# A change to a kernel

A Trainium2 kernel in Tile. Each change is traced through the code before it is run; then its result is given, and at the end why.

## The inputs

From the reference program:

~~~python
D_MODEL = 2048
BATCH = 1
SEQ = 256
DEPTH = 2
CHUNK = 64
N_META = 16
Q_BLOCK = 128
N_MIXERS = 2
RMS_EPS = 1e-6
DA_HEADS = 8
DA_HEAD_DIM = D_MODEL // (2 * DA_HEADS)
DA_V_DIM = 2 * DA_HEAD_DIM
ROPE_THETA = 500000.0
ROPE_DIM = DA_HEAD_DIM // 4
POOL_WINDOWS = (2, 4, 8, 16)
POOL_GROUPS = len(POOL_WINDOWS)
POOL_GROUP_DIM = D_MODEL // POOL_GROUPS
N_ATTN_LAYERS = (DEPTH + 1) // 2
N_POOL_LAYERS = DEPTH // 2
DEPTH_2 = 1
PLE_DIM = 256
NORM_EPS = 1e-6
RW_HEADS = 16
RW_HEAD_DIM = 64
RW_WIDTH = RW_HEADS * RW_HEAD_DIM
RW_DECAY_LORA = 64
RW_A_LORA = 64
RW_GATE_LORA = 160
RW_GN_EPS = 64e-5
RW_COLS = 3 * RW_WIDTH + RW_DECAY_LORA + RW_A_LORA + RW_GATE_LORA
RW_SPLITS = (RW_WIDTH, 2 * RW_WIDTH, 3 * RW_WIDTH, 3 * RW_WIDTH + RW_DECAY_LORA, 3 * RW_WIDTH + RW_DECAY_LORA + RW_A_LORA)
MLA_HEADS = 8
MLA_Q_RANK = 512
MLA_KV_RANK = 512
MLA_NOPE = 128
MLA_ROPE = 64
MLA_V = 128
MLA_COLS = MLA_Q_RANK + MLA_KV_RANK + MLA_ROPE
ROPE_BASE = 10000.0
D_FF = 5632
def setup_inputs(seed=0):
    out = dict(first_inputs(seed))
    for name, value in second_inputs(seed + 1).items():
        if name != "x":
            out[name + "_2"] = value
    return out
def setup_inputs(seed=0):
    import zlib
    import numpy as np
    out = dict(_drawn_inputs(seed))
    spreads = {}
    factors = {'pre_mix_norm_2': 2.904,
     'rw_w2_2': 8.0,
     'rw_k_k_2': 7.636,
     'rw_lnx_w_2': 35.959,
     'rw_lnx_b_2': 36.711,
     'mla_q_norm_2': 8.0,
     'mla_kv_norm_2': 8.0,
     'post_mix_norm_2': 5.35,
     'pre_ffn_norm_2': 4.68,
     'conv_b_2': 4.758,
     'post_ffn_norm_2': 22.845,
     'ple_norm_2': 30.396}
    for name, (base, spread) in spreads.items():
        noise = np.random.default_rng([zlib.crc32(name.encode()), seed]).standard_normal(out[name].shape)
        drawn = base * np.exp(spread * noise) if base else spread * noise
        out[name] = __import__('jax').numpy.asarray(drawn.astype(out[name].dtype))
    for name, factor in factors.items():
        out[name] = (out[name] * factor).astype(out[name].dtype)
    return out
~~~

## The kernel

This version passes the check below. Parts that the changes do not touch are left out, as marked.

~~~python
import heapq
import math
from collections import deque
from contextlib import ExitStack
import numpy as np
import concourse.bass as bass
import concourse.tile as tile
from concourse import mybir
from concourse._compat import with_exitstack
F32 = mybir.dt.float32
F32R = mybir.dt.float32r
I32 = mybir.dt.int32
AF = mybir.ActivationFunctionType
ALU = mybir.AluOpType
AX = mybir.AxisListType
PSUM = bass.MemoryType.PSUM
DRAM = bass.MemoryType.DRAM
D = 2048
KT = 16
S = 256
NM = 16
L1 = S + NM
# ... lines 23 to 27 left out
RC = 32
NCK = S // RC
NEG = -3.0e38
DECAY = math.exp(-0.5)
def rng(a, n):
    return slice(a, a + n)
# ... lines 34 to 55 left out
MU_WD, MU_G, MU_X, MU_R, MU_K, MU_V = 0, 1, 2, 3, 11, 19
# ... lines 57 to 61 left out
class Flow:
# ... lines 63 to 70 left out
    def spawn(self, gen, lane=None, delay=0):
        if lane is None:
            self.push(gen, None, self.now + delay)
            return
        q = self.lanes.setdefault(lane, deque())
        q.append(gen)
        if len(q) == 1:
            self.push(gen, lane, self.now + delay)
    def step(self):
        due, _, gen, lane = heapq.heappop(self.heap)
# ... lines 81 to 92 left out
        to = self.now + n
# ... lines 94 to 97 left out
        for _ in range(100000):
# ... lines 99 to 105 left out
class Weights:
    def __init__(self, nc, dram, raw, hi, lo, ahead, dma_ahead):
# ... lines 108 to 114 left out
        self.done = 0
        self.parts = 1
    def load_to(self, c):
        while self.loaded < min(c, NCHUNK):
# ... lines 119 to 123 left out
    def split_to(self, n):
        while self.done < min(n, NCHUNK):
            c = self.done
            self.load_to(c + 1)
            raw = self.raw.pop(c)
            hi = self.phi.tile([128, CB * 128], F32R, tag="hi", name=f"hi{c}")
            lo = self.plo.tile([128, CB * 128], F32R, tag="lo", name=f"lo{c}")
            w = CB * 128 // self.parts
            for i in range(self.parts):
                s = rng(i * w, w)
                self.nc.scalar.activation(hi[:, s], raw[:, s], AF.Copy)
                self.nc.vector.tensor_tensor(lo[:, s], raw[:, s], hi[:, s].bitcast(F32), ALU.subtract)
            self.hi[c], self.lo[c] = hi, lo
            self.done += 1
    def next(self, spec):
# ... lines 139 to 141 left out
        if b == 0:
            self.hi.pop(c - 1, None)
            self.lo.pop(c - 1, None)
            self.split_to(max(c + self.ahead, c + 1))
            self.load_to(min(c + self.dma_ahead, self.done + 3))
            self.ahead = min(self.ahead + 1, self.most)
        s = rng(b * 128, 128)
        return self.hi[c][:, s], self.lo[c][:, s]
class Acc:
    def __init__(self, ps):
# ... lines 152 to 158 stand in the diff
    ctx.enter_context(tc.manual_schedule())
    def pool(name, bufs=1, space=None, stack=ctx):
        if space is None:
            return stack.enter_context(tc.tile_pool(name=name, bufs=bufs))
        return stack.enter_context(tc.tile_pool(name=name, bufs=bufs, space=space))
    cp = pool("cp")
# ... lines 165 to 170 left out
    stp = pool("stp", 1, PSUM)
    sp = pool("sp", 2)
    W = Weights(nc, wdram, praw, phi, plo, 5, 9)
    F = Flow()
    cst = cp.tile([128, NCS], F32, name="cst")
    vec = cp.tile([128, NV], F32, name="vec")
# ... lines 177 to 180 left out
    for i in range(8):
        nc.sync.dma_start(h[:, rng(2 * i, 2), :], h0[:, rng(2 * i, 2), :])
        W.load_to(min(i + 1, 4))
# ... lines 184 to 188 left out
    def V(name, i=0, n=1):
        return vec[:, rng(VEC[name] + i, n)]
    ident = C("ident", 128)
    ones = C("ones", 128)
# ... lines 193 to 198 stand in the diff
        if len(ring) == 3:
            F.until(lambda: ring[0].free)
            ring.popleft()
        a = Acc(accp.tile([128, 512], F32, tag="acc", name="acc"))
        ring.append(a)
        return a
    def bg_tile(lane=0):
        return bgp[lane].tile([128, 512], F32, tag="bg", name="bg")
    def hi_of(hi, src, scale=1.0):
        nc.scalar.activation(hi, src, AF.Copy, scale=scale)
    def lo_of(lo, src, hi, scale=None):
        if scale is None:
            nc.vector.tensor_tensor(lo, src, hi.bitcast(F32), ALU.subtract)
        else:
            nc.vector.scalar_tensor_tensor(lo, src, scale, hi.bitcast(F32), ALU.mult, ALU.subtract)
    def triple(ps, spec, xh, xl, first, last):
        wh, wl = W.next(spec)
        nc.tensor.matmul(ps, lhsT=wh, rhs=xh, start=first, stop=False)
        nc.tensor.matmul(ps, lhsT=wh, rhs=xl, start=False, stop=False)
        nc.tensor.matmul(ps, lhsT=wl, rhs=xh, start=False, stop=last)
        F.tick(3)
    def mtile(spec, xs, n):
        a = acc_tile()
        ks = len(xs)
        for k in range(ks):
            triple(a.ps[:, :n], spec(k), xs[k][0], xs[k][1], k == 0, k == ks - 1)
        return a
    def mgroup(tiles, pre=None, lead=0, then=None):
        accs = [acc_tile() if i < 3 else Acc(bg_tile((i - 3) // 2)) for i in range(len(tiles))]
        ks = len(tiles[0][1])
        if lead:
            W.ahead = 2
        for k in range(lead):
            pre(k)
        for k in range(ks):
            if lead and k < ks - 2:
                W.ahead = 2
            if pre and k + lead < ks:
                pre(k + lead)
                if then and k + lead == ks - 1:
                    then()
            for a, (spec, xs, n) in zip(accs, tiles):
                triple(a.ps[:, :n], spec(k), xs[k][0], xs[k][1], k == 0, k == ks - 1)
        return accs
    def xlist(t, n, o=0):
        return [(t[:, 0, k, rng(o, n)], t[:, 1, k, rng(o, n)]) for k in range(t.shape[2])]
    class Squares:
        def __init__(self, T, name):
            self.T = T
            self.acc = sp.tile([128, L1], F32, tag=name, name=name, bufs=1)
            self.tail = None
            self.n = 0
        def add(self, src, last=False):
            T = self.T
            if self.n == 0:
                nc.scalar.activation(self.acc[:, :T], src, AF.Square)
            else:
                t = sp.tile([128, L1], F32, tag="tmp", name="sq", bufs=4)
                nc.scalar.activation(t[:, :T], src, AF.Square)
                if last:
                    self.tail = t
# ... lines 260 to 302 stand in the diff
    def into_x(y, rb, hs, T, gain, sq, res=None, keep=None):
        ts = {}
# ... lines 305 to 311 stand in the diff
            if y is not None:
                nc.vector.tensor_tensor(hs[:, k, :], hs[:, k, :], ts.pop(k), ALU.add)
            hi_of(X[:, 0, k, :T], hs[:, k, :], V(gain, k) if gain else 1.0)
            if sq is not None:
                sq.add(hs[:, k, :], k == KT - 1)
            if keep is not None and k % 2:
                nc.sync.dma_start(keep[:, rng(k - 1, 2), :], hs[:, rng(k - 1, 2), :])
        def rest(k):
# ... lines 320 to 325 stand in the diff
                    state[i] += 1
        return run
    def out_proj(name, xs, T, room, gain, ready, group):
        sq = Squares(T, "sqacc")
        def ev(a, m):
            if m < KT - 1:
                yield 5
            sq.add(a.ps[:, :T], m == KT - 1)
            nc.scalar.activation(y[:, m, :], a.ps[:, :T], AF.Copy, scale=V(gain, m))
            a.free = True
        accs = mgroup([(wspec(name, m), xs, T) for m in range(group)], lambda k: F.until(lambda: ready(k)))
        y = room()
        for m in range(KT):
            F.spawn(ev(accs[m] if m < group else mtile(wspec(name, m), xs, T), m))
        F.drain()
        return y, sq
# ... lines 342 to 347 left out
    sq0 = Squares(L1, "sqacc")
    rb0 = Box()
# ... lines 350 to 367 left out
        lps = stp.tile([128, 512], F32, tag="st", name="lps")
# ... lines 369 to 378 left out
        rope_rows.done = True
    rope_rows.done = False
# ... lines 381 to 386 left out
    def attn_head(hd, q, k, v, res):
        vn = ap2.tile([128, 3, 256], F32, tag="vn", name="vn", bufs=1)
# ... lines 389 to 395 left out
        st = ap2.tile([128, 3, 4], F32, tag="ast", name="ast")
# ... lines 397 to 404 left out
        for i in range(2):
# ... lines 406 to 416 left out
            for j in range(3):
                n = QT[j][1]
                nc.scalar.activation(e[:n, rng(SO[j], QK[j])], s[:n, rng(SO[j], QK[j])], AF.Exp,
                                     bias=mx[:n, rng(j, 1)], scale=SCALE1, accum_out=st[:n, j, rng(i, 1)])
# ... lines 421 to 497 left out
    def aspec(kind, hd, i):
        base = {"q": 0, "k": D, "v": 2 * D, "g": 3 * D}[kind] + hd * 256 + i * 128
        return wspec("attn_w_in", 0, base + PERM_INV if kind in "qk" else rng(base, 128))
# ... lines 501 to 503 left out
    def attn_evict(kind, hd, i, a):
# ... lines 505 to 508 left out
        if kind in "qk":
# ... lines 510 to 516 left out
            a.free = True
            nc.gpsimd.tensor_tensor(z[0:48], z[0:48], w[0:48], ALU.add)
            t[tag] = z
        elif kind == "v":
            if i == 0:
                t["v"] = ap2.tile([128, 2, L1], F32, tag="v", name="v", bufs=1)
            nc.vector.tensor_tensor(t["v"][:, i, :], a.ps[:, :L1], rb0.v, ALU.mult)
            a.free = True
            if i == 1:
                yield 24
                F.spawn(attn_head(hd, (t["q0"], t["q1"]), (t["k0"], t["k1"]), t["v"], res), 0)
        else:
            z = ap2.tile([128, L1], F32, tag="gz", name="gz", bufs=1)
            nc.vector.tensor_tensor(z, a.ps[:, :L1], rb0.v, ALU.mult)
            a.free = True
            yield 12
            th = ap2.tile([128, L1], F32, tag="gt", name="gt", bufs=1)
            nc.scalar.activation(th, z, AF.Tanh, scale=0.5)
# ... lines 535 to 538 left out
            while hd not in res:
                yield 6
            nc.gpsimd.tensor_tensor(sg, res[hd][:, i, :], sg, ALU.mult)
            yield 16
            hi_of(AO[:, 0, 2 * hd + i, :], sg)
            yield 16
            lo_of(AO[:, 1, 2 * hd + i, :], sg, AO[:, 0, 2 * hd + i, :])
            ao_done.add(2 * hd + i)
    order = []
    for hd in range(H1):
        order += [("q", hd, 0), ("q", hd, 1), ("k", hd, 0), ("k", hd, 1), ("v", hd, 0), ("v", hd, 1)]
        if 2 <= hd <= 5:
            order += [("g", hd - 2, 0), ("g", hd - 2, 1)]
# ... lines 552 to 566 stand in the diff
        F.spawn(attn_evict(*o, mtile(aspec(*o), xs0, L1)))
    def room0():
        at.close()
# ... lines 570 to 576 stand in the diff
    xsg = xlist(X, S, NM)
# ... lines 578 to 584 stand in the diff
    po_p = pool("po_p", 1, None, b1)
    PO = po_p.tile([128, 2, KT, S], F32R, name="PO")
    pl = ExitStack()
    pp = pool("pp", 2, None, pl)
    psc = pp.tile([128, 16], F32, tag="psc", name="psc", bufs=1)
    nc.vector.tensor_scalar(psc, V("pscale", 0, 16), 0.5, None, ALU.mult)
    po_done = set()
    def evict_u(a, gi, i, mix):
# ... lines 593 to 595 left out
        nc.vector.tensor_tensor(u, a.ps[:, :L1], rb1.v, ALU.mult)
        a.free = True
        x = u
        s, n = 1, L1
        while s < w:
# ... lines 601 to 611 left out
    def evict_pg(a, i, sgs):
        yield 5
        z = pp.tile([128, S], F32, tag="pz", name="pz")
        nc.vector.tensor_tensor(z, a.ps[:, :S], rb1.v[:, NM:], ALU.mult)
        a.free = True
        yield 12
        th = pp.tile([128, S], F32, tag="pth", name="pth")
        nc.scalar.activation(th, z, AF.Tanh, scale=0.5)
# ... lines 620 to 623 left out
    def evict_po(a, m, sgs):
# ... lines 625 to 629 left out
        a.free = True
# ... lines 631 to 635 left out
    def u_tiles(gi):
        mixes[gi] = pp.tile([128, 2, 4, S], F32R, tag="mix", name="mix")
        for i in range(4):
            m = 4 * gi + i
            a = accs[i] if gi == 0 else mtile(*utiles[m])
            F.spawn(evict_u(a, gi, i, mixes[gi]), 2 if gi == 0 else None)
    def g_tiles(gi):
        gates[gi] = {}
        for i in range(4):
            m = 4 * gi + i
            F.spawn(evict_pg(accs[4 + m] if m < 3 else mtile(*gtiles[m]), i, gates[gi]),
                    3 if gi == 0 else None)
    def o_tiles(gi):
        xm = xlist(mixes.pop(gi), S)
        for i in range(4):
            F.spawn(evict_po(mtile(
# ... lines 652 to 659 left out
        if gi < 3:
            g_tiles(gi + 1)
    def room1():
        pl.close()
# ... lines 664 to 670 stand in the diff
        nc.sync.dma_start(out, hx)
        b1.close()
        h_ctx.close()
        return W.plan
# ... lines 675 to 677 left out
    d_y = dp.tile([2, 8, 128, S], F32, name="d_y")
# ... lines 679 to 682 left out
    xs2 = xlist(X, S)
    sq2 = Squares(S, "sqacc2")
    rb2 = Box()
    def win(cols):
        return wspec("w_in_2", 0, cols)
    t2cols = np.concatenate([np.arange(4384, 4416), np.arange(3328, 3360), np.arange(4416, 4448), -np.ones(32, np.int64)])
# ... lines 689 to 695 stand in the diff
    h_ctx.close()
    b2 = ExitStack()
    bp = pool("bp", 1, None, b2)
    omu = bp.tile([128, 27], F32, name="omu")
    nc.vector.tensor_scalar(omu, V("mu", 0, 27), -1.0, 1.0, ALU.mult, ALU.add)
    hw0 = bp.tile([128, 8], F32, name="hw0")
    nc.gpsimd.tensor_scalar(hw0, V("w0", 0, 8), 0.5, None, ALU.mult)
    ha0 = bp.tile([128, 8], F32, name="ha0")
    nc.gpsimd.tensor_scalar(ha0, V("a0", 0, 8), 0.5, None, ALU.mult)
# ... lines 705 to 708 left out
    waX = bp.tile([128, 2, 1, S], F32R, name="waX")
    cosT = bp.tile([128, S], F32, name="cosT")
    sinT = bp.tile([128, S], F32, name="sinT")
    kA = bp.tile([128, S], F32, name="kA")
    kB = bp.tile([128, S], F32, name="kB")
    bones = C("bones", 128)
    shp = pool("shp", 1, None, b2)
    def rope_tables(zk):
# ... lines 717 to 719 left out
        nc.sync.dma_start(pi, positions.to_broadcast([128, S]))
# ... lines 721 to 724 left out
        for dst, off in ((sinT, 0.0), (cosT, 0.25)):
# ... lines 726 to 736 left out
            nc.scalar.activation(dst, r, AF.Sin)
        yield 24
        nc.vector.tensor_scalar(sinT, sinT, C("sgn", 1), None, ALU.mult)
        nc.gpsimd.memset(kA, 0.0)
        nc.gpsimd.memset(kB, 0.0)
# ... lines 742 to 746 left out
        for b in (0, 64):
            nc.vector.tensor_tensor(kA[b : b + 32], u0[b : b + 32], u1[b : b + 32], ALU.add)
            nc.vector.tensor_copy(kB[b + 32 : b + 64], kA[b : b + 32])
    def cs(ap):
        return ap.rearrange("p (c i) -> p c i", i=RC)
    def shift(a, mi, dst, t, zb=None):
        if zb is None:
            zb = t["zb"][t["zn"] % 3]
            t["zn"] += 1
        nc.vector.tensor_tensor(zb[:, 1:], a.ps[:, :S], rb2, ALU.mult)
        a.free = True
        yield 10
        x = t["sp"].tile([128, S], F32, tag="zt", name="zt", bufs=2)
        nc.scalar.activation(x, zb[:, 1:], AF.Copy, scale=omu[:, rng(mi, 1)])
        yield 14
        p, q = zb[:, :S], x
        if len(dst.shape) == 3:
            p, q = cs(p), cs(q)
        nc.vector.scalar_tensor_tensor(dst, p, V("mu", mi), q, ALU.mult, ALU.add)
    sl_ctx = ExitStack()
    sl = pool("sl", 1, None, sl_ctx)
    rec = {}
    def open_scan(b):
        for n, shape in (
            ("ar", [128, 4, NCK, 64]), ("gm", [128, 4, NCK, 64]), ("kb", [128, NCK, 4, 64]),
            ("uv", [128, NCK, 4, 64]), ("pc", [128, 4, NCK]),
# ... lines 773 to 779 stand in the diff
        t["cb"] = t["sp"].tile([128, NCK, 48], F32, name="cb")
        nc.gpsimd.memset(t["cb"][:, :, 0:16], 0.0)
        t["pb"] = []
        for i in range(2):
            pb = t["sp"].tile([128, NCK, RC + 1], F32, name=f"pb{i}")
# ... lines 785 to 787 left out
        for i in range(3):
            zb = t["sp"].tile([128, S + 1], F32, name=f"zb{i}")
            nc.gpsimd.memset(zb[:, 0:1], 0.0)
            t["zb"].append(zb)
# ... lines 792 to 798 stand in the diff
        cb, pb = t["cb"], t["pb"][p % 2]
        nc.vector.tensor_scalar(ca[:, :, 16:], ca[:, :, 16:], 1.0, None, ALU.add)
        sq = tmp("sq", bufs=1)
        nc.scalar.activation(sq, k, AF.Square, scale=V("kk", p))
        kk0, b0, k2, rka = (tmp(n) for n in ("kk0", "b0", "k2", "rka"))
# ... lines 804 to 806 left out
        rkb = tmp("rkb", [128, 128], 1)
# ... lines 808 to 811 left out
        x, y_ = ca, cb
# ... lines 813 to 818 left out
        ps = bg_tile(1)
        nc.tensor.matmul(ps[:, 0:S], lhsT=rkb, rhs=rka, start=True, stop=True)
        nc.tensor.matmul(ps[0:2, rng(S, S)], lhsT=bones[:, 0:128:64], rhs=sq, start=True, stop=True)
        yield 12
        nc.scalar.activation(pb[:, :, 1:], x[:, :, 16:], AF.Exp, scale=-0.5 * DECAY)
        pinv = cs(tmp("rka"))
        nc.scalar.activation(pinv, x[:, :, 16:], AF.Exp, scale=0.5 * DECAY)
        ss = tmp("sq", bufs=1)[0:2]
        nc.scalar.activation(ss, ps[0:2, rng(S, S)], AF.Copy)
        bv = tmp("bv", bufs=1)
        nc.vector.tensor_tensor(cs(bv), cs(ps[:, 0:S]), vt[:, :, 64:96], ALU.mult)
# ... lines 830 to 835 left out
        box.v = (kk0, b0, k2, pinv, pb)
    def gram(p, b, r, vt, box):
# ... lines 838 to 852 left out
        ps = bg_tile()
# ... lines 854 to 871 left out
        for half in range(2):
# ... lines 873 to 876 left out
            pv = ps.rearrange("p (c f) -> p c f", c=4)
            cc = rng(half * 4, 4)
# ... lines 879 to 883 left out
    def solve(b):
# ... lines 885 to 888 left out
        HR = RC // 2
        m = sl.tile([128, RC, RC], F32, tag="yn", name="m")
        s = sl.tile([128, RC], F32, tag="ssv", name="ssv")
        T = sl.tile([128, HR, RC], F32, tag="tts", name="tts")
# ... lines 893 to 970 left out
                St = sl.tile([128, 4, 64], F32, tag="S", name="S", bufs=2)
# ... lines 972 to 981 left out
    def post(b, lane):
# ... lines 983 to 987 left out
        def bc(a):
            return a.rearrange("p (g o) -> p g o", o=1).to_broadcast([128, 16, 64])
        nc.vector.tensor_reduce(mean, yn, AX.X, ALU.add)
        nc.vector.tensor_scalar(mean, mean, 1.0 / 64, None, ALU.mult)
        yield 4
        nc.gpsimd.tensor_tensor(yn, yn, bc(mean), ALU.subtract)
# ... lines 994 to 997 left out
        nc.vector.tensor_reduce(var, sqt, AX.X, ALU.add)
# ... lines 999 to 1002 left out
        nc.gpsimd.tensor_tensor(yn, yn, bc(rs), ALU.mult)
        yield 70
        for q in range(4):
# ... lines 1006 to 1008 left out
            ps = bg_tile(lane)
            for k in range(2):
                nc.tensor.transpose(ps[:, rng(k * 128, 128)],
                                    t["yn"][:, k, q].rearrange("p h v -> p (h v)"), ident)
            yield 10
            yo = sl.tile([128, S], F32, tag="yo", name="yo", bufs=2)
            nc.vector.tensor_scalar(yo, ps[:, :S], V("lnw", p), V("lnb", p), ALU.mult, ALU.add)
            yield 18
            nc.gpsimd.tensor_tensor(yo, yo, bv, ALU.add)
            yield 12
            nc.sync.dma_start(d_y[0, p], yo)
        t["done"] = True
    TOP = np.concatenate([np.arange(64), -np.ones(64, np.int64)])
    BOT = np.concatenate([-np.ones(64, np.int64), np.arange(64)])
    def pair_in(p, b, begun=()):
        t = rec[b]
        sp_ = t["sp"]
        def ev(a, mi, dst):
# ... lines 1027 to 1039 stand in the diff
        k = sp_.tile([128, S], F32, tag="zk", name="zk", bufs=2)
        vt = sp_.tile([128, NCK, 96], F32, tag="zv", name="zv", bufs=2)
# ... lines 1042 to 1057 stand in the diff
                yield _
            t["begun"].add(p)
        F.spawn(prelim(p, b, r, k, vt, ca, ta_, box), 5)
        F.spawn(run(), 0)
    def gate(i):
        def ev(a):
            yield 5
            z = shp.tile([128, S], F32, tag="gz", name="gz2", bufs=2)
            nc.vector.tensor_tensor(z, a.ps[:, :S], rb2, ALU.mult)
            a.free = True
            yield 12
            nc.scalar.activation(z, z, AF.Tanh, scale=0.5)
            yield 16
            nc.sync.dma_start(d_g[i], z)
        F.spawn(ev(mtile(win(rng(4448 + i * 128, 128)), xs2, S)))
    gates = deque(range(32))
    def fill_until(cond, keep=0):
        while not cond():
            if len(gates) > keep:
                gate(gates.popleft())
            else:
                F.until(cond)
    W.parts = 2
    open_batch(0)
    rec["wa"] = False
    zkr = sl.tile([128, S + 1], F32, tag="tts", name="zkr")
    nc.gpsimd.memset(zkr[:, 0:1], 0.0)
    def first_tiles(i, a):
        mi = (MU_WD, MU_G, MU_X)[i]
        z = shp.tile([128, S], F32, tag="zs", name="z0", bufs=3)
        yield 1
        for _ in shift(a, mi, z, rec[0], zkr if i == 2 else None):
            yield _
        yield 12
        if i == 0:
            nc.scalar.activation(z[0:64], z[0:64], AF.Tanh)
# ... lines 1094 to 1105 left out
        if i == 2:
            for _ in rope_tables(zkr[:, 1:]):
                yield _
    for i in range(3):
        F.spawn(first_tiles(i, accs[i]))
    for p in range(4):
        pair_in(p, 0, accs[3:6] if p == 0 else ())
    def scan(b):
        for f in (solve, chain):
            for _ in f(b):
                yield _
        F.spawn(post(b, 1 - b), 5 if b == 0 else 0)
    F.spawn(scan(0), 0)
    fill_until(lambda: rec[0]["closed"], 6)
# ... lines 1120 to 1122 left out
    F.spawn(scan(1), 0)
    if upto == "scan":
# ... lines 1125 to 1127 left out
        nc.sync.dma_start(out, d_y[0])
        return W.plan
    fill_until(lambda: rec[1]["closed"], 6)
    ml_ctx = ExitStack()
    ml = pool("ml", 1, None, ml_ctx)
    cX = []
    rbl = [Box(), Box()]
    def ev_c(a, t, i, gn, sq, j):
        yield 5
        z = shp.tile([128, S], F32, tag="zs", name="cz", bufs=3)
        nc.vector.tensor_tensor(z, a.ps[:, :S], rb2, ALU.mult)
# ... lines 1139 to 1150 stand in the diff
        cX.append(t)
        sq = Squares(S, ("sqacc", "sqacc2")[j])
        for i in range(4):
# ... lines 1154 to 1204 stand in the diff
            while rb.v is None:
                yield 4
            t = ml.tile([128, S], F32, tag=tag, name=tag, bufs=1)
            nc.vector.tensor_tensor(t, a.ps[:, :S], rb.v, ALU.mult)
            a.free = True
            box.v = t
        def ev_pe(a, box):
            yield 5
            while rbl[0].v is None:
                yield 4
            pe = ml.tile([128, S], F32, tag="pe", name="pe", bufs=2)
            t = sp.tile([128, L1], F32, tag="tmp", name="pet", bufs=4)[:, :S]
            nc.vector.tensor_tensor(pe, a.ps[:, :S], rbl[0].v, ALU.mult)
            a.free = True
            nc.vector.tensor_tensor(t[0:64], pe[64:128], sinT[64:128], ALU.mult)
            nc.vector.tensor_tensor(t[64:128], pe[0:64], sinT[0:64], ALU.mult)
            nc.gpsimd.tensor_tensor(pe, pe, cosT, ALU.mult)
# ... lines 1222 to 1245 stand in the diff
        gate(gates.popleft())
    F.drain()
    W.parts = 1
    ml_ctx.close()
# ... lines 1250 to 1255 left out
    for i in range(2):
        t = br.tile([128, 8, S], F32, tag=f"yF{i}", name=f"yF{i}")
        for p in range(0, 8, 2):
            nc.gpsimd.dma_start(t[:, p : p + 2, :], d_y[i, p : p + 2].rearrange("k p t -> p k t"))
# ... lines 1260 to 1269 left out
    xg = xlist(gX, S)
    GB = np.concatenate([-np.ones(32, np.int64), np.arange(128, 160), -np.ones(64, np.int64)])
    y_done = set()
    def ev_yg(a, p):
# ... lines 1274 to 1276 left out
        a.free = True
# ... lines 1278 to 1281 left out
    for p in range(8):
        cc = rng(p * 128, 128)
        F.spawn(ev_yg(mtile(lambda k: ("rw_g2_2", rng(0, 128) if k == 0 else GB, cc), xg, S), p))
# ... lines 1285 to 1289 left out
    F.spawn(split_mla(), delay=30)
    for i in range(4):
        nc.gpsimd.dma_start(h[:, rng(4 * i, 4), :], d_h[:, rng(4 * i, 4), :])
    mixed = set()
    def ev_br(a, j, m, g):
        yield 5
        if j == 0:
            nc.vector.scalar_tensor_tensor(mA[:, m, :], g, 1.0, a.ps[:, :S], ALU.add, ALU.mult)
            a.free = True
# ... lines 1299 to 1302 left out
        a.free = True
# ... lines 1304 to 1308 left out
        hi_of(X[:, 0, m, :S], t, 0.5)
        yield 16
        lo_of(X[:, 1, m, :S], t, X[:, 0, m, :S], 0.5)
        mixed.add(m)
    for j, name in enumerate(("w_branch_rw_2", "w_branch_mla_2")):
        xb = xlist(yX[j], S)
        if j == 0:
            accs = mgroup([(wspec(name, m), xb, S) for m in range(4)], lambda k: F.until(lambda: k in y_done))
        for m in range(KT):
            a = accs[m] if j == 0 and m < 4 else mtile(wspec(name, m), xb, S)
# ... lines 1319 to 1325 stand in the diff
        br_ctx.close()
        return W.plan
    sq3 = Squares(S, "sqacc2")
    rb3 = Box()
    def up_spec(j, half):
        return wspec("w_up_2", half * NF + j)
# ... lines 1332 to 1338 stand in the diff
    ff = ExitStack()
    fy = pool("fy", 1, None, ff)
    y = fy.tile([128, KT, S], F32, name="y3")
    f2 = ExitStack()
# ... lines 1343 to 1347 left out
    nc.gpsimd.dma_start(pf, pT)
# ... lines 1349 to 1354 left out
    F.spawn(split_p())
# ... lines 1356 to 1361 left out
    gated, fdone = {}, set()
    cvec = fp.tile([128, 4 * 88], F32, name="cvec")
    nc.sync.dma_start(cvec, vecs[:, NV:])
    def ev_up(a, j, half):
# ... lines 1366 to 1368 left out
        nc.vector.tensor_tensor(xb[:, 2:], a.ps[:, :S], rb3, ALU.mult)
        a.free = True
        yield 5
        t = fp.tile([128, S], F32, tag=f"ft{half}", name=f"ft{half}", bufs=3)
        nc.scalar.activation(t, xb[:, 2:], AF.Identity, bias=cvec[:, rng(264 + m, 1)], scale=cvec[:, rng(176 + m, 1)])
# ... lines 1374 to 1391 left out
        while j not in gated:
# ... lines 1393 to 1400 left out
    xf = xlist(fX, S)
    sq = Squares(S, "sqacc")
    def ev_down(a, m, half):
        if half == 0:
            yield 5
            nc.scalar.activation(y[:, m, :], a.ps[:, :S], AF.Copy)
            a.free = True
# ... lines 1408 to 1411 left out
        a.free = True
        if m < KT - 1:
            yield 4
        sq.add(y[:, m, :], m == KT - 1)
        nc.scalar.activation(y[:, m, :], y[:, m, :], AF.Copy, scale=V("postffn", m))
    for half in range(2):
        for j in range(half * HF, (half + 1) * HF):
            for v in range(2):
                i = 2 * j + v
                if i < G:
                    F.spawn(ev_up(accs[i], j, v), delay=14 * i)
                else:
                    F.spawn(ev_up(mtile(*ups[i]), j, v))
        def dspec(m):
            return lambda k: ("w_down_2", rng((half * HF + k) * 128, 128), rng(m * 128, 128))
        accs2 = mgroup([(dspec(m), xf, S) for m in range(4)], lambda k: F.until(lambda: half * HF + k in fdone))
        for m in range(KT):
            F.spawn(ev_down(accs2[m] if m < 4 else mtile(dspec(m), xf, S), m, half))
    F.drain()
    f2.close()
    ep = pool("ep", 1, None, ff)
    ep2 = pool("ep2", 1, None, ff)
# ... lines 1434 to 1440 stand in the diff
        a.free = True
    for m in range(KT):
        F.spawn(ev_e(mtile(wspec("w_ple_2", m), xe, S), m))
    F.until(lambda: rb.v is not None)
    y4 = ep.tile([128, KT, S], F32, name="y4")
    sq = Squares(S, "sqacc")
    def ev_p(a, m):
# ... lines 1448 to 1451 left out
        nc.scalar.activation(t, a.ps[:, :S], AF.Tanh, scale=0.5)
        a.free = True
        yield 0 if last else 10
        nc.vector.scalar_tensor_tensor(y4[:, m, :], t, 1.0, e[:, m, :], ALU.add, ALU.mult)
        yield 0 if last else 4
# ... lines 1457 to 1467 stand in the diff
        eng.tensor_tensor(y4[:, k, :], y4[:, k, :], rb.rearrange("p (o t) -> p o t", o=1).to_broadcast([128, 2, S]), ALU.mult)
        eng.tensor_tensor(h[:, k, :], h[:, k, :], y4[:, k, :], ALU.add)
        nc.sync.dma_start(out[:, k, :], h[:, k, :])
    ff.close()
    return W.plan
# ... lines 1473 to 1477 left out
def constants():
# ... lines 1479 to 1481 left out
    put("ident", np.eye(128, dtype=np.float32))
    put("ones", np.ones((128, 128), np.float32))
# ... lines 1484 to 1487 left out
    cc = np.ones((128, L1), np.float32)
    cc[0:16] = cos
    cc[32:48] = cos
    put("cos", cc)
# ... lines 1492 to 1509 left out
    for i, (name, rows, cols) in enumerate(plan):
# ... lines 1511 to 1546 left out
def host_inputs(x):
    tok = np.concatenate([x["meta_tokens"], x["x"][0]], axis=0)
    pt = x["p_2"][0, 0]
# ... lines 1550 to 1576 left out
~~~

## The check

Each version is built for the chip and then run in the instruction-level simulator with its race detector on. The run must end, and the outputs must be finite and agree with the reference within bounds. A version can fail by a data race, a semaphore race, a deadlock, NaN or inf, wrong values, a read of memory that it has not written, or a refusal by the build. The simulator fills memory that was never written with NaN and refuses most reads of bytes that still belong to an earlier tile. Tile gives a tile its slot at its first write; tiles of one tag take their slots in the order in which the code first writes them, while other ready work may be reordered; a deadlock over slots is found when the kernel is built.

## Change 1, to the kernel above

~~~diff
--- before.py
+++ after.py
@@ -152,7 +152,7 @@
         self.ps = ps
         self.free = False
 class Box:
-    v = None
+    v = ps = None
 @with_exitstack
 def trunk_kernel(ctx, tc, out, wdram, vecs, consts, h0, pT, positions, upto=None):
     nc = tc.nc
@@ -193,6 +193,10 @@
     gX = cp.tile([128, 2, 2, S], F32R, name="gX")
     mhalf = cp.tile([128, 4], F32, name="mhalf")
     nc.gpsimd.memset(mhalf, -0.5)
+    over = {}
+    for n in (D, 512):
+        over[n] = cp.tile([128, 1], F32, name=f"over{n}")
+        nc.gpsimd.memset(over[n], 1.0 / n)
     X = xp.tile([128, 2, KT, L1], F32R, name="X")
     ring = deque()
     def acc_tile():
@@ -260,43 +264,37 @@
                 else:
                     nc.gpsimd.tensor_tensor(self.acc[:, :T], self.acc[:, :T], t[:, :T], ALU.add)
             self.n += 1
-    def rstd(box, sq, scale, eps, name, p=sp, waits=(0, 0, 0, 0)):
+    def rstd(box, sq, D_, eps, name, p=sp, waits=(0, 0, 0)):
         T = sq.T
         n = 68 if T == L1 else 128
         nt = T // n
         st = stp.tile([128, 512], F32, tag="st", name="st")
-        for j in range(nt):
-            nc.tensor.matmul(st[:n, rng(j, 1)], lhsT=sq.acc[:, rng(j * n, n)], rhs=ones[:, 0:1],
-                             start=True, stop=sq.tail is None)
-            if sq.tail is not None:
-                nc.tensor.matmul(st[:n, rng(j, 1)], lhsT=sq.tail[:, rng(j * n, n)], rhs=ones[:, 0:1],
-                                 start=False, stop=True)
+        for i, src in enumerate((sq.acc, sq.tail)):
+            for j in range(nt):
+                nc.tensor.matmul(st[:n, rng(i * nt + j, 1)], lhsT=src[:, rng(j * n, n)], rhs=over[D_],
+                                 start=True, stop=True)
         yield waits[0]
         m = sp.tile([128, 4], F32, tag="rs_m", name="rs_m")
-        nc.vector.tensor_scalar(m[:n, :nt], st[:n, :nt], scale, eps, ALU.mult, ALU.add)
+        nc.vector.tensor_copy(m[:n, :nt], st[:n, :nt])
+        nc.vector.scalar_tensor_tensor(m[:n, :nt], st[:n, rng(nt, nt)], eps, m[:n, :nt], ALU.add, ALU.add)
         r = sp.tile([128, 4], F32, tag="rs_r", name="rs_r")
         nc.gpsimd.tensor_tensor(r[:n, :nt], m[:n, :nt], mhalf[:n, :nt], ALU.pow)
         yield waits[1]
-        dg = sp.tile([128, L1], F32, tag="tmp", name="rs_d", bufs=4)
-        nc.vector.tensor_tensor(
-            dg[:n, :T].rearrange("p (j i) -> p j i", j=nt),
-            ident[:n, :n].rearrange("p (o i) -> p o i", o=1).to_broadcast([n, nt, n]),
-            r[:n, :nt].rearrange("p (j o) -> p j o", o=1).to_broadcast([n, nt, n]),
-            ALU.mult,
-        )
+        bc = stp.tile([128, 512], F32, tag="st", name="st_b")
+        for j in range(nt):
+            nc.tensor.matmul(bc[:, rng(j * n, n)], lhsT=r[:n, rng(j, 1)].to_broadcast([n, 128]),
+                             rhs=ident[:n, :n], start=True, stop=True)
         yield waits[2]
-        bc = stp.tile([128, 512], F32, tag="st", name="st_b")
-        nc.tensor.matmul(bc[:, :T], lhsT=ones[:n, :], rhs=dg[:n, :T], start=True, stop=True)
-        yield waits[3]
         rb = p.tile([128, T], F32, tag=name, name=name, bufs=1)
         nc.scalar.activation(rb, bc[:, :T], AF.Copy)
+        box.ps = bc[:, :T]
         box.v = rb
-    EASY = (10, 20, 8, 8)
-    def rstd_now(sq, scale, eps, name, p=sp):
+    EASY = (16, 22, 10)
+    def rstd_now(sq, D_, eps, name, p=sp):
         b = Box()
-        for _ in rstd(b, sq, scale, eps, name, p):
+        for _ in rstd(b, sq, D_, eps, name, p):
             pass
-        return b.v
+        return b
     def wspec(name, m, cols=None):
         c = rng(m * 128, 128) if cols is None else cols
         return lambda k: (name, rng(k * 128, 128), c)
@@ -305,7 +303,8 @@
         def product(k):
             if y is not None and k < KT:
                 ts[k] = res.tile([128, T], F32, tag="res", name="res", bufs=3)
-                (nc.gpsimd if k % 2 else nc.vector).tensor_tensor(ts[k], y[:, k, :], rb, ALU.mult)
+                eng, r = (nc.gpsimd, rb.v) if k % 2 else (nc.vector, rb.v if k else rb.ps)
+                eng.tensor_tensor(ts[k], y[:, k, :], r, ALU.mult)
         def add(k):
             if k >= KT:
                 return
@@ -320,6 +319,10 @@
             lo_of(X[:, 1, k, :T], hs[:, k, :], X[:, 0, k, :T], V(gain, k) if gain else None)
         state = [0, 0, 0]
         def run(k):
+            if state[0] == 0:
+                product(0)
+                add(0)
+                state[:2] = [1, 1]
             for i, (f, ahead) in enumerate(((product, 3), (add, 1), (rest, 0))):
                 while state[i] <= min(k + ahead, KT - 1):
                     f(state[i])
@@ -552,15 +555,17 @@
     for hd in range(4, 8):
         order += [("g", hd, 0), ("g", hd, 1)]
     def after0():
-        for _ in rstd(rb0, sq0, 1.0 / D, 1e-6, "rb", waits=EASY):
+        for _ in rstd(rb0, sq0, D, 1e-6, "rb", waits=EASY):
             yield _
         yield 8
         rope_rows()
         F.spawn(lam())
     xs0 = xlist(X, L1)
     G = 6
-    accs = mgroup([(aspec(*o), xs0, L1) for o in order[:G]],
-                  into_x(None, None, h, L1, "pre0", sq0), 3, lambda: F.spawn(after0()))
+    pre0 = into_x(None, None, h, L1, "pre0", sq0)
+    pre0(0)
+    W.split_to(1)
+    accs = mgroup([(aspec(*o), xs0, L1) for o in order[:G]], pre0, 2, lambda: F.spawn(after0()))
     for o, a in zip(order, accs):
         F.spawn(attn_evict(*o, a))
     for o in order[G:]:
@@ -570,7 +575,7 @@
         return pool("y_p", 1, None, b1).tile([128, KT, L1], F32, name="y")
     y, sq = out_proj("attn_w_out", xlist(AO, L1), L1, room0, "post0", lambda k: k in ao_done, 3)
     rp_ = pool("rp0", 1, None, b1)
-    rb = rstd_now(sq, 1.0 / D, 1e-6, "rb")
+    rb = rstd_now(sq, D, 1e-6, "rb")
     sq1 = Squares(L1, "sqacc2")
     rb1 = Box()
     xsu = xlist(X, L1)
@@ -578,7 +583,7 @@
     utiles = [(wspec("pool_w_in", i), xsu, L1) for i in range(16)]
     gtiles = [(wspec("pool_w_in", 16 + i), xsg, S) for i in range(16)]
     accs = mgroup(utiles[:4] + gtiles[:3], into_x(y, rb, h, L1, "pre1", sq1, rp_), 3,
-                  lambda: F.spawn(rstd(rb1, sq1, 1.0 / D, 1e-6, "rb2", waits=EASY)))
+                  lambda: F.spawn(rstd(rb1, sq1, D, 1e-6, "rb2", waits=EASY)))
     F.until(lambda: rb1.v is not None)
     b1.close()
     b1 = ExitStack()
@@ -664,7 +669,7 @@
         return pool("y_p1", 1, None, b1).tile([128, KT, S], F32, name="y1")
     y, sq = out_proj("pool_w_out", xlist(PO, S), S, room1, "post1", lambda k: k in po_done, 4)
     rp_ = pool("rp1", 1, None, b1)
-    rb = rstd_now(sq, 1.0 / D, 1e-6, "rb")
+    rb = rstd_now(sq, D, 1e-6, "rb")
     hx = h[:, :, NM:]
     if upto == "b1":
         into_x(y, rb, hx, S, None, None, rp_)(KT)
@@ -689,7 +694,7 @@
     accs = mgroup([(win(c), xs2, S) for c in (rng(3072, 128), rng(3200, 128), t2cols, rng(0, 128),
                                               rng(1024, 128), rng(2048, 128))],
                   into_x(y, rb, hx, S, "premix", sq2, rp_, d_h), 3,
-                  lambda: F.spawn(rstd(rb2, sq2, 1.0 / D, 1e-6, "rb2", waits=EASY)))
+                  lambda: F.spawn(rstd(rb2, sq2, D, 1e-6, "rb2", waits=EASY)))
     F.until(lambda: rb2.v is not None)
     rb2 = rb2.v
     b1.close()
@@ -773,7 +778,7 @@
         ):
             rec[b][n] = sl.tile(shape, F32, tag=n, name=f"{n}{b}")
     def open_batch(b):
-        t = {"ready": set(), "begun": set(), "closed": False, "done": False}
+        t = {"ready": dict.fromkeys(range(4 * b, 4 * b + 4), 0), "begun": set(), "closed": False, "done": False}
         rec[b] = t
         t["ctx"] = ExitStack()
         t["sp"] = pool(f"scp{b}", 1, None, t["ctx"])
@@ -792,7 +797,7 @@
     def prelim(p, b, r, k, vt, ca, ta, box):
         t = rec[b]
         sp_ = t["sp"]
-        while p not in t["ready"]:
+        while t["ready"][p] < 5:
             yield 6
         def tmp(n, shape=None, bufs=2):
             return sp_.tile(shape or [128, S], F32, tag=n, name=n, bufs=bufs)
@@ -1027,13 +1032,14 @@
             yield 5
             for _ in shift(a, mi, dst, t):
                 yield _
-        def ev_tanh(a, dst, src, bias):
+            yield 12
+            t["ready"][p] += 1
+        def ev_tanh(a, dst, view, bias):
             yield 5
-            nc.scalar.activation(dst, src, AF.Tanh, bias=bias, scale=0.5)
+            nc.scalar.activation(dst, view(a.ps[:, :S]), AF.Tanh, bias=bias, scale=0.5)
             a.free = True
-            if dst is ta_:
-                yield 12
-                t["ready"].add(p)
+            yield 12
+            t["ready"][p] += 1
         if p % 4 >= 2:
             fill_until(lambda: (p - 2) in t["begun"], 6)
         r = sp_.tile([128, S], F32, tag="zr", name="zr", bufs=2)
@@ -1042,16 +1048,23 @@
         ca = sp_.tile([128, NCK, 48], F32, tag="ca", name="ca", bufs=2)
         ta_ = sp_.tile([128, S], F32, tag="ta", name="ta", bufs=2)
         nc.gpsimd.memset(ca[:, :, 0:16], 0.0)
-        for i, (mi, dst) in enumerate(((MU_R, r), (MU_K, k), (MU_V, vt[:, :, 64:96]))):
+        def tile(i, mi, dst):
             a = begun[i] if begun else mtile(win(rng(i * 1024 + p * 128, 128)), xs2, S)
             F.spawn(ev(a, mi + p, dst), delay=28 if begun and i else 0)
-        xw = xlist(waX, S)
-        cc = rng(p * 128, 128)
-        fill_until(lambda: rec["wa"])
-        a = mtile(lambda k: ("rw_w2_2", TOP, cc), xw, S)
-        F.spawn(ev_tanh(a, ca[:, :, 16:], cs(a.ps[:, :S]), hw0[:, rng(p, 1)]))
-        a = mtile(lambda k: ("rw_a2_2", BOT, cc), xw, S)
-        F.spawn(ev_tanh(a, ta_, a.ps[:, :S], ha0[:, rng(p, 1)]))
+        def lora(name, rows, dst, *args):
+            fill_until(lambda: rec["wa"])
+            a = mtile(lambda k: (name, rows, rng(p * 128, 128)), xlist(waX, S), S)
+            F.spawn(ev_tanh(a, dst, *args))
+        tile(0, MU_R, r)
+        if begun:
+            tile(1, MU_K, k)
+            tile(2, MU_V, vt[:, :, 64:96])
+        lora("rw_w2_2", TOP, ca[:, :, 16:], cs, hw0[:, rng(p, 1)])
+        if not begun:
+            tile(1, MU_K, k)
+        lora("rw_a2_2", BOT, ta_, lambda a: a, ha0[:, rng(p, 1)])
+        if not begun:
+            tile(2, MU_V, vt[:, :, 64:96])
         box = Box()
         def run():
             for _ in gram(p, b, r, vt, box):
@@ -1139,12 +1152,12 @@
         a.free = True
         yield 12
         hi_of(t[:, 0, i, :], z, V(gn, i))
-        sq.add(z)
+        sq.add(z, i == 3)
         yield 16
         lo_of(t[:, 1, i, :], z, t[:, 0, i, :], V(gn, i))
         if i == 3:
             yield 10
-            for _ in rstd(rbl[j], sq, 1.0 / 512, 1e-6, f"rbl{j}", ml, EASY):
+            for _ in rstd(rbl[j], sq, 512, 1e-6, f"rbl{j}", ml, EASY):
                 yield _
     for j, (c0, gn) in enumerate(((3360, "qn"), (3872, "kvn"))):
         t = ml.tile([128, 2, 4, S], F32R, name=f"cX{j}")
@@ -1154,51 +1167,69 @@
             F.spawn(ev_c(mtile(win(rng(c0 + i * 128, 128)), xs2, S), t, i, gn, sq, j))
     xq, xkv = xlist(cX[0], S), xlist(cX[1], S)
     SCALE2 = 192 ** -0.5
-    begun = {-2, -1}
-    def mla_head(hd, q, pe, kpe, k, v):
-        ps = bg_tile(1)
-        for o, qo, n in ((0, 0, 128), (128, 128, 256)):
-            nc.tensor.matmul(ps[:, rng(o, n)], lhsT=q[:, rng(qo, 128)], rhs=k[:, :n], start=True, stop=False)
-            nc.tensor.matmul(ps[:, rng(o, n)], lhsT=pe[:, rng(qo, 128)], rhs=kpe[:, :n], start=False, stop=True)
+    begun = {-1}
+    def mla_heads(j, q, pe, k, v):
+        two = range(2)
+        part = ((0, 0, 128), (128, 128, 256))
+        ps = [bg_tile(1) for i in two]
+        for i in two:
+            for o, qo, n in part:
+                nc.tensor.matmul(ps[i][:, rng(o, n)], lhsT=q[i][:, rng(qo, 128)], rhs=k[i][:, :n],
+                                 start=True, stop=False)
+                nc.tensor.matmul(ps[i][:, rng(o, n)], lhsT=pe[:, rng(qo, 128)], rhs=(kA, kB)[i][:, :n],
+                                 start=False, stop=True)
+        yield 14
+        st = ml.tile([128, 2, 4], F32, tag="mst", name="mst")
+        e = ml.tile([128, 2, 384], F32, tag="me", name="me")
+        for i in two:
+            nc.vector.memset(ps[i][0:64, rng(64, 64)], NEG)
+            nc.vector.memset(ps[i][0:64, rng(128 + 192, 64)], NEG)
+            for u, (o, _, n) in enumerate(part):
+                nc.vector.tensor_reduce(st[:, i, rng(u, 1)], ps[i][:, rng(o, n)], AX.X, ALU.max)
+        nc.vector.tensor_scalar(st[:, :, 0:2], st[:, :, 0:2], -SCALE2, None, ALU.mult)
+        yield 16
+        for i in two:
+            for u, (o, _, n) in enumerate(part):
+                nc.scalar.activation(e[:, i, rng(o, n)], ps[i][:, rng(o, n)], AF.Exp, bias=st[:, i, rng(u, 1)],
+                                     scale=SCALE2, accum_out=st[:, i, rng(2 + u, 1)])
+        yield 16
         pv = bg_tile(1)
-        for i in range(2):
-            nc.tensor.transpose(pv[:, rng(i * 128, 128)], v[:, rng(i * 128, 128)], ident)
-        begun.add(hd)
-        yield 12
-        nc.vector.memset(ps[0:64, rng(64, 64)], NEG)
-        nc.vector.memset(ps[0:64, rng(128 + 192, 64)], NEG)
-        st = ml.tile([128, 4], F32, tag="mst", name="mst")
-        e = ml.tile([128, 384], F32, tag="me", name="me")
-        for i, (o, n) in enumerate(((0, 128), (128, 256))):
-            nc.vector.tensor_reduce(st[:, rng(i, 1)], ps[:, rng(o, n)], AX.X, ALU.max)
-        nc.vector.tensor_scalar(st[:, 0:2], st[:, 0:2], -SCALE2, None, ALU.mult)
+        for i in two:
+            for u in two:
+                nc.tensor.transpose(pv[:, rng(i * 256 + u * 128, 128)], v[i][:, rng(u * 128, 128)], ident)
+        begun.add(j)
+        nc.vector.reciprocal(st[:, :, 2:4], st[:, :, 2:4])
+        for i in two:
+            for u, (o, _, n) in enumerate(part):
+                nc.vector.tensor_scalar(e[:, i, rng(o, n)], e[:, i, rng(o, n)], st[:, i, rng(2 + u, 1)], None,
+                                        ALU.mult)
         yield 8
-        for i, (o, n) in enumerate(((0, 128), (128, 256))):
-            nc.scalar.activation(e[:, rng(o, n)], ps[:, rng(o, n)], AF.Exp, bias=st[:, rng(i, 1)],
-                                 scale=SCALE2, accum_out=st[:, rng(2 + i, 1)])
-        vn = ml.tile([128, S], F32, tag="mvn", name="mvn")
-        nc.scalar.activation(vn, pv[:, :S], AF.Copy)
+        vn = ml.tile([128, 512], F32, tag="mvn", name="mvn")
+        nc.scalar.activation(vn, pv, AF.Copy)
+        yield 22
+        pT = ml.tile([128, 2, 384], F32, tag="mpT", name="mpT")
+        pt = [bg_tile(1) for i in two]
+        for i in two:
+            for u in range(3):
+                nc.tensor.transpose(pt[i][:, rng(u * 128, 128)], e[:, i, rng(u * 128, 128)], ident)
+        yield 8
+        nc.scalar.activation(pT[:, 0, :], pt[0][:, :384], AF.Copy)
+        nc.vector.tensor_copy(pT[:, 1, :], pt[1][:, :384])
         yield 20
-        nc.vector.reciprocal(st[:, 2:4], st[:, 2:4])
-        for i, (o, n) in enumerate(((0, 128), (128, 256))):
-            nc.vector.tensor_scalar(e[:, rng(o, n)], e[:, rng(o, n)], st[:, rng(2 + i, 1)], None, ALU.mult)
-        yield 24
-        pt = bg_tile(1)
-        for i in range(3):
-            nc.tensor.transpose(pt[:, rng(i * 128, 128)], e[:, rng(i * 128, 128)], ident)
-        yield 6
-        pT = ml.tile([128, 384], F32, tag="mpT", name="mpT")
-        nc.scalar.activation(pT, pt[:, :384], AF.Copy)
-        yield 24
         po = bg_tile(1)
-        nc.tensor.matmul(po[:, 0:128], lhsT=vn[:, 0:128], rhs=pT[:, 0:128], start=True, stop=True)
-        nc.tensor.matmul(po[:, rng(128, 128)], lhsT=vn[:, 0:128], rhs=pT[:, rng(128, 128)], start=True, stop=False)
-        nc.tensor.matmul(po[:, rng(128, 128)], lhsT=vn[:, rng(128, 128)], rhs=pT[:, rng(256, 128)], start=False, stop=True)
+        for i in two:
+            a, b = i * 256, i * 256 + 128
+            nc.tensor.matmul(po[:, rng(a, 128)], lhsT=vn[:, rng(a, 128)], rhs=pT[:, i, 0:128], start=True, stop=True)
+            nc.tensor.matmul(po[:, rng(b, 128)], lhsT=vn[:, rng(a, 128)], rhs=pT[:, i, rng(128, 128)],
+                             start=True, stop=False)
+            nc.tensor.matmul(po[:, rng(b, 128)], lhsT=vn[:, rng(b, 128)], rhs=pT[:, i, rng(256, 128)],
+                             start=False, stop=True)
         yield 8
-        yo = ml.tile([128, S], F32, tag="myo", name="myo", bufs=1)
-        nc.vector.tensor_copy(yo, po[:, :S])
-        yield 6
-        nc.sync.dma_start(d_y[1, hd], yo)
+        yo = ml.tile([128, 512], F32, tag="myo", name="myo")
+        nc.vector.tensor_copy(yo, po)
+        yield 14
+        for i in two:
+            nc.sync.dma_start(d_y[1, 2 * j + i], yo[:, rng(i * 256, 256)])
     def mla_pair(j):
         def ev(a, box, tag, rb):
             yield 5
@@ -1222,24 +1253,24 @@
             nc.gpsimd.tensor_tensor(pe, pe, t, ALU.add)
             yield 16
             box.v = pe
-        def start(hd, bs, kpe):
+        def start(bs):
             while any(b.v is None for b in bs):
                 yield 4
-            yield 8
-            q, pe, k, v = (b.v for b in bs)
-            F.spawn(mla_head(hd, q, pe, kpe, k, v), 1)
+            yield 12
+            v = [b.v for b in bs]
+            F.spawn(mla_heads(j, v[1::3], v[0], v[2::3], v[3::3]), 1)
         hds = (2 * j, 2 * j + 1)
         b = np.arange(32)
         pcols = np.concatenate([hd * 192 + o + b for o in (128, 160) for hd in hds])
-        bpe = Box()
-        F.spawn(ev_pe(mtile(wspec("mla_w_q_up_2", 0, pcols), xq, S), bpe))
+        fill_until(lambda: j - 1 in begun, 3)
+        bs = [Box() for i in range(7)]
+        F.spawn(ev_pe(mtile(wspec("mla_w_q_up_2", 0, pcols), xq, S), bs[0]))
         for i, hd in enumerate(hds):
-            fill_until(lambda: hd - 2 in begun, 3)
-            bs = [Box(), bpe, Box(), Box()]
-            F.spawn(ev(mtile(wspec("mla_w_q_up_2", 0, rng(hd * 192, 128)), xq, S), bs[0], f"mq{i}", rbl[0]))
-            F.spawn(ev(mtile(wspec("mla_w_kv_up_2", 0, rng(hd * 256, 128)), xkv, S), bs[2], f"mk{i}", rbl[1]))
-            F.spawn(ev(mtile(wspec("mla_w_kv_up_2", 0, rng(hd * 256 + 128, 128)), xkv, S), bs[3], f"mv{i}", rbl[1]))
-            F.spawn(start(hd, bs, (kA, kB)[i]))
+            for n, (name, c0, rb) in enumerate((("mla_w_q_up_2", hd * 192, rbl[0]), ("mla_w_kv_up_2", hd * 256, rbl[1]),
+                                                ("mla_w_kv_up_2", hd * 256 + 128, rbl[1]))):
+                F.spawn(ev(mtile(wspec(name, 0, rng(c0, 128)), (xq, xkv, xkv)[n], S), bs[1 + 3 * i + n],
+                           f"m{'qkv'[n]}{i}", rb))
+        F.spawn(start(bs))
     for j in range(4):
         mla_pair(j)
     while gates:
@@ -1319,7 +1350,7 @@
             F.spawn(ev_br(a, j, m, gts.pop(j * KT + m)))
     y, sq = out_proj("w_out_2", xs2, S, lambda: mA, "postmix", lambda k: k in mixed, 4)
     rp_ = pool("rp2", 1, None, br_ctx)
-    rb = rstd_now(sq, 1.0 / D, 1e-6, "rb")
+    rb = rstd_now(sq, D, 1e-6, "rb")
     if upto == "mix":
         into_x(y, rb, h, S, None, None, rp_)(KT)
         nc.sync.dma_start(out, h)
@@ -1332,7 +1363,7 @@
     ups = [(up_spec(j, v), xs2, S) for j in range(NF) for v in range(2)]
     G = 6
     accs = mgroup(ups[:G], into_x(y, rb, h, S, "preffn", sq3, rp_), 3,
-                  lambda: F.spawn(rstd(rb3, sq3, 1.0 / D, 1e-6, "rb2", waits=EASY)))
+                  lambda: F.spawn(rstd(rb3, sq3, D, 1e-6, "rb2", waits=EASY)))
     F.until(lambda: rb3.v is not None)
     rb3 = rb3.v
     br_ctx.close()
@@ -1434,7 +1465,7 @@
     e = ep.tile([128, KT, S], F32, name="e")
     xe = xlist(pX, S)
     rb = Box()
-    F.spawn(rstd(rb, sq, 1.0 / D, 1e-6, "rb", waits=(6, 12, 6, 6)))
+    F.spawn(rstd(rb, sq, D, 1e-6, "rb", waits=(10, 14, 8)))
     def ev_e(a, m):
         yield 5
         nc.scalar.activation(e[:, m, :], a.ps[:, :S], AF.Copy, scale=0.5)
@@ -1457,11 +1488,11 @@
         sq.add(y4[:, m, :], last)
         nc.scalar.activation(y4[:, m, :], y4[:, m, :], AF.Copy, scale=V("plen", m))
     accs = mgroup([(wspec("w_ple_gate_2", m), xs2, S) for m in range(7)],
-                  into_x(y, rb.v, h, S, None, None, ep2), 3)
+                  into_x(y, rb, h, S, None, None, ep2), 3)
     for m in range(KT):
         F.spawn(ev_p(accs[m] if m < 7 else mtile(wspec("w_ple_gate_2", m), xs2, S), m))
     F.drain()
-    rb = rstd_now(sq, 1.0 / D, 1e-6, "rb")
+    rb = rstd_now(sq, D, 1e-6, "rb").v
     for i in range(8):
         k = rng(2 * i, 2)
         eng = nc.gpsimd if i in (2, 5) else nc.vector
~~~

### Trace

1. Hunks in order.
- `Box` gains `ps`.
- `over` adds two [128,1] F32 tiles in `cp`, memset by gpsimd.
- `rstd` is rewritten: it uses the `st` slot, `rs_m`, `rs_r`, and no `rs_d`.
- `rstd_now` returns the Box.
- `into_x` reads `rb.ps` for k=0, and `run` starts with `product(0)`, `add(0)`.
- Layer 0 calls `pre0(0)` and `W.split_to(1)`, then uses lead 2.
- Callers pass `D` or 512.
- `ready` becomes a counter dict.
- `pair_in` is reordered.
- `ev_c` marks its last square.
- `mla_head` becomes `mla_heads` over two heads, with doubled `ml` tiles and `bg_tile(1)` used in a new order.
- `mla_pair` starts once per pair.
- The last `rstd_now` takes `.v`.

2. `rstd` sums. For T=272, n=68 and nt=4; the columns are i*4+j = 0..7. For T=256, n=128 and nt=2, columns 0..3. Each matmul is `start=True, stop=True` into its own column. A start clears the bits of the whole bank, but nothing accumulates later, and the Trainium skill's PSUM page says only bits are cleared, not data. So earlier columns survive. `tensor_copy` takes columns 0..nt-1, and `scalar_tensor_tensor` forms (tail + eps) + acc with one PSUM input, which is legal. The 1/D factor sits in `over[D_]` (2048 or 512), so the mean square is the same as before.

3. Is `sq.tail` ever None, now that the test is gone? `into_x` passes `k == KT - 1`; `out_proj`, `ev_down` and `ev_p` pass a last flag; `ev_c` now passes `i == 3`. In `add`, with n != 0 and `last`, `self.tail = t`. With four `ev_c` calls spawned in order at equal delays, i=3 comes last. All printed callers are covered.

4. Does the tail of `ev_c` lose its `tmp` slot (bufs=4) before the stats matmul? From `sq.add(z, i == 3)` there are 16 + 10 ticks to the first `rstd` lines. For j=0 the next tiles take 16 triples, 48 ticks each, so at most one more square. For j=1 the pair-0 tiles take 12 ticks, and one `pet` may be taken. That is fewer than four new tiles.

5. Broadcast. `lhsT=r[:n, rng(j, 1)].to_broadcast([n, 128])` is a stationary operand with column step 0; `rhs=ident[:n, :n]`. The output at [m,i] is r[i] for all 128 rows, columns j*n..j*n+n, and 4*68 = 272 fills T. Partitions come from dim 0 and the later dim is an element step, so the form is legal; the data is fp32, so fast weight load does not apply. `r` comes from gpsimd `pow`, ordered by Tile.

6. `stp` has one buffer. `bc` takes the slot after `st`'s two Vector readers, both written earlier. `box.ps` lengthens `bc`'s life to `product(0)`. Is another `st` tile written between? After `rstd_now` come Squares, lists and `mgroup`, whose `pre(0)` runs `product(0)`; the next `rstd` comes from `then`, at the last `pre`. In the PLE part, `F.until(lambda: rb.v is not None)` is followed by `mgroup`; no printed line there opens an `st`. ScalarE's copy of `bc` and Vector's read share a bank, and Tile serializes a same-bank pair of engines. gpsimd gets `rb.v` (SBUF) on odd k, so it never touches PSUM.

7. `run` first trip, k=0: `product(0)`, `add(0)`, state [1,1,0]; then products 1..3, `add(1)`, `rest(0)`. The `res` tiles are 3 deep: 0 is consumed before 3 is written. A middle trip, k=7: product 10, add 8, rest 7; live tiles 8, 9, 10. Last: min clips at 15. For layer 0, `pre0(0)` leaves state at [4,2,1], so the second `pre(0)` in `mgroup` does nothing. Lead 2 reaches `pre(15)` at k=13, where `then` fires. `split_to(1)` splits chunk 0, which is loaded already; `next` later finds `done` at 1.

8. Readiness. Each pair raises `ready[p]` three times in `ev` and twice in `ev_tanh`: 5, as `< 5` asks. Keys are 4b..4b+3; the calls for batch 1 are left out, but the first batch uses p 0..3. The data of r, k and v are now counted too, so `prelim` emits after their writers. In the `begun` case the order stays r, k, v, w2, a2; otherwise r, w2, k, a2, v. Every tile gets an eviction that sets `a.free`. `lora` waits for `wa` before its `mtile`. Weight blocks are taken through `W.next`, with an unchanged count of triples and `W.plan` returned, so order may move. The local name `tile` hides the module only inside `pair_in`, which uses `sp_.tile`.

9. `mla_heads` PSUM. `mgroup` with 7 tiles needs two tiles of lane 1, so at least two slots are taken as given. ps0 and ps1 fill both. `pv` is written after the Exps of both are emitted, so it takes ps0's slot. pt0 follows ps1, pt1 follows pv after the `vn` copy, and po follows pt0 after the `pT` copy. The next pair's ps0 follows pt1, ps1 follows po, whose readers are emitted. Lane 1 runs heads one after another, so each new first write waits only on instructions already written: no cycle from this function. `post(0, 1)` also uses `bgp[1]` from lane 5, but it was spawned when `scan(0)` ended, before batch 1's lane-0 work; its exact end depends on lines left out.

10. Are the two-head indices right? `bs[1 + 3*i + n]` gives q at 1,4, k at 2,5, v at 3,6; slices `[1::3]`, `[2::3]`, `[3::3]` match. `kA`, `kB` go to i=0,1 as before. In ps, region 0:128 closes before region 128:384 starts. In po, the b group (start, then accumulate) closes before the next a start clears the bank's bits. `pv` is fully written by four 128-column transposes before its 512-column read; `pt` reads 384 of 384 written. `e` and `pT` have 2*384 columns; the normalisation uses st columns 2,3 after the accumulators and `reciprocal`. The two `pT` copies read different banks. `yo` halves go to `d_y[1, 2*j+i]`.

11. Does pair j+1 overwrite `mq`, `mk`, `mv` (bufs=1) early, or stall? `begun.add(j)` stands after the QK matmuls and the v transposes, the last readers of those tiles. `fill_until(lambda: j - 1 in begun, 3)` precedes the next pair's tiles; for j=0, -1 is present. For j=1, the heads have been spawned through `start`, so the wait ends. `pe` has two buffers.

12. Space. `ml` grows from 4+384+256+384+256 = 1284 to 8+768+512+768+512 = 2568 columns, about 5.0 KiB per partition. The total cannot be formed, since pool sizes are left out. `over` adds little.

13. Weighing. No fault is found in arithmetic, counts or slots. The riskiest new access is `rb.ps`, closed by `product(0)` running at the start of `run`, before any later `st` tile. Remaining doubts are the 5 KiB in `ml` and lane-1 interleaving with unprinted code. The forecast is a pass.

Verdict before the run: it passes the check (chance of passing: 79 in 100).

### Result

The version passed the check.

## Why change 1 passed

A near version read memory that it had not written, or went out of bounds:

~~~text
RuntimeError: Attempt to read data for sbuf tensor ca_10725 (id: 1328) accessed memory that's potentially conflicting with
  - oT_4090 (line 489, id: 475)
  - win2_8603 (line 606, id: 1058)
  - psg2_9001 (line 626, 
~~~

From that version to this one:

~~~diff
--- before.py
+++ after.py
@@ -779,5 +779,5 @@
             rec[b][n] = sl.tile(shape, F32, tag=n, name=f"{n}{b}")
     def open_batch(b):
-        t = {"ready": set(), "begun": set(), "closed": False, "done": False}
+        t = {"ready": dict.fromkeys(range(4 * b, 4 * b + 4), 0), "begun": set(), "closed": False, "done": False}
         rec[b] = t
         t["ctx"] = ExitStack()
@@ -798,5 +798,5 @@
         t = rec[b]
         sp_ = t["sp"]
-        while p not in t["ready"]:
+        while t["ready"][p] < 5:
             yield 6
         def tmp(n, shape=None, bufs=2):
@@ -1033,11 +1033,12 @@
             for _ in shift(a, mi, dst, t):
                 yield _
-            if mi == MU_V + p:
-                yield 12
-                t["ready"].add(p)
+            yield 12
+            t["ready"][p] += 1
         def ev_tanh(a, dst, view, bias):
             yield 5
             nc.scalar.activation(dst, view(a.ps[:, :S]), AF.Tanh, bias=bias, scale=0.5)
             a.free = True
+            yield 12
+            t["ready"][p] += 1
         if p % 4 >= 2:
             fill_until(lambda: (p - 2) in t["begun"], 6)
~~~

The weak place is `prelim`, whose first instruction reads `ca[:, :, 16:]`. That instruction must be written after the w2 `ev_tanh`, and the rest of `prelim`, which takes r, k, vt and ta, after the other `ev_tanh` and all three `ev` calls. This version counts all five: each `ev` and each `ev_tanh` does `t["ready"][p] += 1`, and `prelim` loops on `while t["ready"][p] < 5`.

The near version signalled only under `if mi == MU_V + p`. With `begun`, V's eviction is spawned before the two `lora` calls. Its signal can come 28+5+10+14+12 = 69 ticks later, likely during `fill_until(lambda: rec["wa"])`; the setter of `wa` is unprinted. `prelim` is spawned after the second `lora`, which takes 3 ticks, while the w2 `ev_tanh` first yields 5. So `ca` is read with only `ca[:, :, 0:16]` written by the memset. The message names `ca` and earlier tiles (`oT`, `win2`, `psg2`) as owners of those bytes; that the pair was p = 0 is likely. Without `begun`, V is computed last, behind both `lora` calls.

The old kernel signalled from the `ta_` Tanh, made last. The rule, from the code and message: a read must be written after its writer, or the slot can still show older tiles' bytes, as here, or memory that was never written. The simulator pass says nothing about the chip.

The trace in hindsight. Step 8 decided it: three `ev` plus two `ev_tanh` make 5, and it noted that with `begun` the order stays r, k, v, w2, a2, which is where a V-only signal breaks. Recounted and agreeing: state [4,2,1] and `then` at k=13 in step 7, and 1284 to 2568 columns (5136 bytes) in step 12. Step 13 ranked `rb.ps` as riskiest, but the near run broke at `ready`. Step 9 inferred at least two slots in `bgp[1]` from `mgroup`, and left the end of `post(0, 1)` to unprinted lines; step 8 left batch 1's calls there, and step 12 the total space. The pass settles these doubts for build and simulator.

To carry over. When a change reorders the producers behind a readiness flag, check for each call variant that the flag waits for every producer of what the consumer reads, rather than for the one assumed to be last.
